# A change to a kernel

A Trainium2 kernel in raw Bass. Each change is traced through the code before it is run; then its result is given, and at the end why.

## The inputs

From the reference program:

~~~python
D_MODEL = 1024
BATCH = 1
SEQ = 512
DEPTH = 1
GRID_W = 64
CTX_LEN = 256
D_MIX = D_MODEL
GLA_WIDTH = D_MIX // 2
GLA_HEADS = 4
GLA_DV = GLA_WIDTH // GLA_HEADS
GLA_DK = GLA_DV // 2
GLA_QK = GLA_HEADS * GLA_DK
GLA_LOWRANK = 16
GLA_TAU = 16.0
GLA_CHUNK = 64
SC_WIDTH = D_MIX - GLA_WIDTH
D_FF = 2816
EPS = 1e-6
COL_K = 0
COL_V = COL_K + GLA_QK
COL_AF = COL_V + GLA_WIDTH
COL_AB = COL_AF + GLA_LOWRANK
COL_Q = COL_AB + GLA_LOWRANK
COL_OG = COL_Q + GLA_QK
COL_SB = COL_OG + GLA_WIDTH
COL_SC = COL_SB + SC_WIDTH
COL_SX = COL_SC + SC_WIDTH
D_IN = COL_SX + SC_WIDTH
POOL_WINDOWS = (2, 4, 8, 16)
N_POOL_GROUPS = len(POOL_WINDOWS)
POOL_WIDTH = D_MODEL
POOL_GROUP = POOL_WIDTH // N_POOL_GROUPS
HEAD_DIM = 64
N_Q_HEADS = D_MODEL // HEAD_DIM
N_KV_HEADS = 2
GQA_GROUP = N_Q_HEADS // N_KV_HEADS
WINDOW = 128
BLOCK = 128
ROPE_DIM = HEAD_DIM // 4
ROPE_THETA = 500000.0
Q_WIDTH = N_Q_HEADS * HEAD_DIM
KV_WIDTH = N_KV_HEADS * HEAD_DIM
CONV_WIDTH = 3
def setup_inputs(seed=0):
    out = dict(first_inputs(seed))
    for name, value in second_inputs(seed + 1).items():
        if name != "x":
            out[name + "_2"] = value
    return out
def setup_inputs(seed=0):
    import zlib
    import numpy as np
    out = dict(_drawn_inputs(seed))
    spreads = {}
    factors = {'b_af': 3.888,
     'b_ab': 5.084,
     'g_head': 3.786,
     'b_sc': 8.0,
     'b_cf': 8.0,
     'attn_norm_2': 2.886,
     'b_gate_2': 3.86,
     'q_norm_2': 8.0,
     'k_norm_2': 8.0,
     'sinks_2': 52.571,
     'conv_b_2': 5.133,
     'ffn_norm_2': 3.351}
    for name, (base, spread) in spreads.items():
        noise = np.random.default_rng([zlib.crc32(name.encode()), seed]).standard_normal(out[name].shape)
        drawn = base * np.exp(spread * noise) if base else spread * noise
        out[name] = jnp.asarray(drawn.astype(out[name].dtype))
    for name, factor in factors.items():
        out[name] = (out[name] * factor).astype(out[name].dtype)
    return out
~~~

## The kernel

This version passes the check below. Parts that the changes do not touch are left out, as marked.

~~~python
import concourse.bass as bass
from concourse import mybir
from contextlib import ExitStack
import numpy as np
F32 = mybir.dt.float32
F32R = mybir.dt.float32r
I32 = mybir.dt.int32
ALU = mybir.AluOpType
ACT = mybir.ActivationFunctionType
AX = mybir.AxisListType
P = 128
D = 1024
T = 512
TC = 256
KT = D // P
EPS = 1e-6
GH, DK, DV = 4, 64, 128
TAU = 16.0
CHUNKS = T // P
ALL_CHUNKS = (T + TC) // P
FF = 2816
FT = FF // P
# ... lines 23 to 25 left out
KV = 2
NQK = QH + KV
HALF_ROPE = 8
BLOCKS = T // P
POOL_WINDOWS = (2, 4, 8, 16)
COL_K, COL_V, COL_AF, COL_Q, COL_OG = 0, 256, 768, 800, 1056
# ... lines 32 to 91 left out
class Order:
    def __init__(self, engine, semaphore):
        self.engine, self.semaphore, self.count, self.loop = engine, semaphore, 0, None
    def done(self, instruction):
        instruction.then_inc(self.semaphore, 1)
        self.count += 1
    def wait(self):
        self.engine.wait_ge(self.semaphore, self.count if self.loop is None else self.loop[0] * self.loop[1] + self.count)
    def start(self, i, per_turn, turns):
        self.loop, self.base, self.turns = (i, per_turn), self.count, turns
    def end(self):
        assert self.count - self.base == self.loop[1], (self.count - self.base, self.loop[1])
        self.count, self.loop = self.base + self.loop[1] * self.turns, None
def build_program(nc, a, out):
    ctx = ExitStack()
    scope = [ctx]
    def sb(name, shape, dt=F32):
# ... lines 109 to 122 left out
    xT = sb("xT", [P, KT, T])
    small = sb("small", [P, 96])
# ... lines 125 to 131 left out
    mod = sb("mod", [P, 48, 2])
    scale_in = sb("scale_in", [P, 3, KT])
# ... lines 134 to 137 left out
    token_root, token_rinv = token_stat[:, 0], token_stat[:, 1]
# ... lines 139 to 145 left out
    H = region(32, [("h_hi", [P, KT, T], F32R), ("h_lo", [P, KT, T], F32R)], [("result", [P, BLOCKS, D], F32)],
               [("mo2", [P, KT, T], F32)])
    h_hi, h_lo, result, mo2 = H["h_hi"], H["h_lo"], H["result"], H["mo2"]
    N = region(14, [("norm_sq", [P, 2, T], F32), ("norm_acc", [P, T], F32), ("norm_root", [P, T], F32),
# ... lines 150 to 154 left out
    M = {}
# ... lines 156 to 187 left out
    norm_sq, norm_acc, norm_root, norm_rinv, norm_t, g_e, g_z, g_att, g_qe, ada_acc_1, kd, v2, pt_sb, share = N.values()
    hc_hi, hc_lo, ys_hi, ys_lo, p1, p2, yg_hi, yg_lo = (M[k] for k in (
        "hc_hi", "hc_lo", "ys_hi", "ys_lo", "p1", "p2", "yg_hi", "yg_lo"))
    x_tok, v_tok, B, mo, G, og, SS, ctxT, k_ctx, s_tmp, oT, ada = (M[k] for k in (
        "x_tok", "v_tok", "B", "mo", "G", "og", "SS", "ctxT", "k_ctx", "s_tmp", "oT", "ada"))
    ada_first, cond_wide = M["ada_first"], M["cond_wide"]
    par_rows, cond_rows, al, gw, c_sc, c_p, c_acc = (M[k] for k in ("par_rows", "cond_rows", "al", "gw", "c_sc", "c_p", "c_acc"))
    f_hi, f_lo, f_acc, f_act = (M[k] for k in ("f_hi", "f_lo", "f_acc", "f_act"))
    ada_acc = (M["ada_acc_0"], ada_acc_1) * 3 + (norm_root, norm_rinv)
    pl_hi, pl_lo, y2_hi, y2_lo, ya, qkv, rinv_2, ga, squares2, qT, kT, pw, rot, scores_sb = (M[k] for k in (
        "pl_hi", "pl_lo", "y2_hi", "y2_lo", "ya", "qkv", "rinv_2", "ga", "squares2", "qT", "kT", "pw", "rot", "scores_sb"))
    ps = ctx.enter_context(nc.psum_tensor("ps", [P, 8, 512], F32))
    ahead_hi, ahead_lo = (f_hi[:, k:k + 2, :].rearrange("p k t -> p (k t)") for k in (FT - 4, FT - 2))
    def const(name, n=1, rows=P):
        return cst[0:rows, CONST[name]:CONST[name] + n]
    def column(name, i=0, n=1):
        return par[:, bass.ds(PAR[name] + i, n)]
    LV = len(LEVELS)
# ... lines 206 to 215 stand in the diff
    PAR_LOADS += [("w_cf_a", 0, 110, row("w_cf")[0:110, :]), ("w_cf_b", 0, 88, row("w_cf")[110:198, :]),
                  ("conv_w_2_a", 0, 88, row("conv_w_2")[0:88, :]), ("conv_w_2_b", 0, 44, row("conv_w_2")[88:132, :])]
    PAR_DMAS = len(PAR_LOADS)
    sems = {}
    def S(name):
        if name not in sems:
            sems[name] = ctx.enter_context(nc.semaphore(name))
        return sems[name]
    def columns(w, first):
        return lambda i: (w[0:D, bass.ds(first + P * i, P)].rearrange("(k p) m -> p k m", p=P), KT)
# ... lines 226 to 236 left out
    w_in, w_in2 = a["w_in"], a["w_in_2"]
# ... lines 238 to 260 left out
    ADA_PAIRS, FIRST_SLOTS = 8, 5
# ... lines 262 to 273 left out
    def load_ada(engine, n):
        chunk, k = n // 4, 2 * (n % 4)
        place, loaded, _ = ada_place(n)
        engine.dma_start(place, a["w_ada"][k * P:(k + 2) * P, 2048 + 512 * chunk:2560 + 512 * chunk]
                         .rearrange("(k p) m -> p k m", p=P)).then_inc(loaded, 16)
    def pieces_after(u):
        first = {3: 0, 4: 5, 5: 9, 6: 9, 7: 13, 8: 21, 9: DOWN_FIRST}
        return range(first[u], first[u + 1]) if u in first and u + 1 in first else ()
    def load_par_rows(engine, half):
        engine.wait_ge(S("rows_cleared"), 1)
        for name, first, n, src in PAR_LOADS[half::2]:
            r = PAR[name] + first
            engine.dma_start(par_rows[r % P:r % P + n, r // P, :], src).then_inc(S("par_loaded"), 16)
    def squares_of(k):
        return (norm_root, norm_rinv[:, 0:2 * TC].rearrange("p (i t) -> p i t", i=2)) if k == 1 else (norm_acc, norm_sq)
    def stat_bank(k):
        return {1: 6, 3: 4, 5: 0}.get(k, 7)
# ... lines 291 to 297 stand in the diff
        return S("units_done"), FIRST[name] + len(DOWN_PIECES) * (m + 1)
    OUT_GROUPS = [(0, 4, t, t) for t in range(BLOCKS)] + [(4, 7, t, t) for t in range(BLOCKS)] + [(7, 8, 0, BLOCKS - 1)]
    OUT_BANKS = [7, 0, 1, 2, 3, 4, 5, 7, 0]
    def out_ready(m):
        return (S("units_done"), FIRST["out_g"] + m // 2 + 1) if m % 2 else (S("out_done"), m // 2 + 1)
    MIX_BANKS = [0, 2, 3, 1, 7, 4, 5, 6]
    CROSS_BANK, WEIGHED_BANK, SQUARE_BANK, MOMENT_BANK = MIX_BANKS[0:4]
    NORMED_BANKS = MIX_BANKS[6:8]
    weights_squared = small[:, 24:32]
    moment_columns = small[:, 72:74]
    twice_mean = small[:, 76:77]
    first_moment, second_moment = small[:, 40:44], small[:, 36:40]
    def moment(i):
        return ps[:, MOMENT_BANK, 0:2 * BLOCKS].rearrange("p (t i) -> p t i", i=2)[:, :, i]
    HEAD_PARTS = [slice(0, QH // 2), slice(QH // 2, QH), slice(QH, NQK)]
# ... lines 313 to 319 left out
        first = lambda step: min(2 * step, step + 3 * (16 - EARLY) - 4 * BLOCKS)
        return [(EARLY + i // 3, i % 3) for i in range(first(s), first(s + 1))]
    def gate_done_in(s):
        return next((tile for tile, part in gate_parts(s) if part == 2), None)
    def x_done(r, m):
# ... lines 325 to 334 stand in the diff
        def load_unit(u, slot, source):
            src, n = source
            if not isinstance(u, int) or u >= 4:
                sp.wait_ge(S("lo_split"), u - 3)
            used = n * src.shape[-1]
            sp.dma_start(raw[:, slot, 0:used].rearrange("p (k m) -> p k m", k=n), src).then_inc(raw_loaded[slot], 16)
        for i, name in enumerate(("c", "c_ctx")):
            sp.dma_start(cond_rows[KT * i:KT * (i + 1), :], row(name)).then_inc(S("cond_loaded"), 16)
# ... lines 343 to 360 stand in the diff
                if period == 1:
                    return source(turn * 4 + r)
                return source[r % period](turn * (4 // period) + r // period)
            if u0 + n <= FIRST["out_s"]:
                for i in range(n):
# ... lines 366 to 372 stand in the diff
                        load_ada(sp, n_piece)
                    if u0 + i == 4:
                        sp.dma_start(masks[:, :, :], a["masks"]).then_inc(S("masks_loaded"), 16)
                        sp.dma_start(head_norms[:, 0, :], a["q_norm_2"].partition_broadcast(P)).then_inc(S("heads_loaded"), 16)
                        sp.dma_start(head_norms[:, 1, :], a["k_norm_2"].partition_broadcast(P)).then_inc(S("heads_loaded"), 16)
                        sp.dma_start(sinks[:, :], a["sinks_2"].partition_broadcast(P)).then_inc(S("heads_loaded"), 16)
                        with nc.allow_non_contiguous_dma(reason="512 positions, tokens on partitions"):
                            sp.dma_start(positions[:, :], a["positions_2"].rearrange("(t p) -> p t", p=P)).then_inc(S("heads_loaded"), 16)
                continue
            if n == DOWN_UNITS:
                with sp.Fori(0, DOWN_UNITS // 12) as turn:
                    for r in range(12):
                        load_unit(turn * 12 + (u0 + r), (u0 + r) % 4, source(turn * 4 + r // 3, r % 3))
                continue
            if n >= 8:
                with sp.Fori(0, n // 4) as turn:
# ... lines 389 to 392 left out
        for n, (k0, k1, t0, t1) in enumerate(OUT_GROUPS):
            sp.wait_ge(S("result_copied"), n + 1)
# ... lines 395 to 397 left out
        sp.wait_ge(S("stored"), 16 * len(OUT_GROUPS))
    @block.gpsimd
    def _(pool):
        HEAD_COLUMNS = 16
        def split(u, slot, loads):
            pool.wait_ge(raw_loaded[slot], loads)
            if not isinstance(u, int) or u >= 2:
                pool.wait_ge(S("units_done"), u - 1)
            few = raw[:, slot, 0:HEAD_COLUMNS]
            pool.tensor_tensor(w_hi[:, slot % 2, 0:HEAD_COLUMNS], few, const("ones", HEAD_COLUMNS), ALU.mult).then_inc(S("hi_split"), 1)
# ... lines 408 to 440 left out
    def _(pe):
# ... lines 442 to 447 left out
        def channels(dst, slot, hi, lo, tiles=range(KT), first=0, last=KT - 1):
            for k in tiles:
                mm = triple(dst, w_hi[:, slot, k * P:(k + 1) * P], w_lo[:, slot, k * P:(k + 1) * P],
                            hi[:, k, :], lo[:, k, :], k == first, k == last)
            return mm
        def tokens(dst, slot, hi, lo, k, k_unit, width, t, first, last):
            return triple(dst, hi[:, k, t * P:(t + 1) * P], lo[:, k, t * P:(t + 1) * P],
                          w_hi[:, slot, k_unit * width:(k_unit + 1) * width],
                          w_lo[:, slot, k_unit * width:(k_unit + 1) * width], first, last)
        def two_units(u, i, banks, before=lambda at: None, lag=4):
            wait_unit(u)
            for at in range(KT + lag):
                before(at)
                for n in range(2):
# ... lines 462 to 464 left out
                    if n == 0:
                        pe.wait_ge(*h_done(i, k))
                    elif k == 0:
                        wait_unit(u + 1)
                    mm = channels(ps[:, banks[n], :], (u + n) % 2, h_hi, h_lo, [k])
# ... lines 470 to 480 stand in the diff
            pe.wait_ge(S("ada_added"), 8 * chunk + 8)
            bank = 1 if chunk < 6 else 0
            if chunk == 0:
                pe.wait_ge(S("proj_copied"), 8)
            for i in range(4):
                mm = nc.tensor.matmul(ps[:, bank, 4 * chunk + i:4 * chunk + i + 1], ada_acc[chunk][:, i * P:(i + 1) * P],
                                      const("ones"), start=True, stop=True)
            mm.then_inc(S("ada_out"), 1)
        def sum_squares(k, n):
            pe.wait_ge(S("norm_added"), added(k, ADDS[k]))
            whole = ADDS[k] == KT - 1
            acc = squares_of(k)[0]
            for t in range(n // P):
                mm = nc.tensor.matmul(ps[:, stat_bank(k), t:t + 1], acc[:, t * P:(t + 1) * P], const("mean"),
                                      start=(t == 0), stop=whole, skip_group_check=True)
            if not whole:
                pe.wait_ge(S("norm_squared"), squared(k, KT - 1))
                for t in range(n // P):
                    mm = nc.tensor.matmul(ps[:, stat_bank(k), t:t + 1], norm_sq[:, (KT - 1) % 2, t * P:(t + 1) * P], const("mean"),
                                          start=False, stop=True, skip_group_check=True)
            mm.then_inc(S("norm_ss"), 1)
        def spread(k, n, done):
            pe.wait_ge(S("norm_inverted"), SUMMED.index(k) + 1)
            for t in range(n // P):
                mm = nc.tensor.matmul(ps[:, stat_bank(k), t * P:(t + 1) * P], token_rinv[:, k, t:t + 1].broadcast_to([P, P]),
                                      const("ident", P), start=True, stop=True)
            mm.then_inc(S(done), 1)
        def moment_sums(src, i, cols, first=False):
# ... lines 509 to 517 left out
        def moment_columns_summed():
            pe.wait_ge(S("norm_added"), added(2, ADDS[2]))
# ... lines 520 to 522 left out
            pe.wait_ge(S("norm_squared"), squared(2, KT - 1))
            moment_sums(norm_sq[:, 1, :], 0, moment_columns).then_inc(S("norm_ss"), 1)
# ... lines 525 to 527 left out
            cross_sums(norm_t[:, 1, :], False).then_inc(S("norm_ss"), 1)
        def turn_inputs(ns):
            for n in ns:
                if n in (0, 4):
                    pe.wait_ge(S(f"x_loaded_{n // 4}"), 16)
                elif n == 8:
                    pe.wait_ge(S("par_loaded"), PAR_DMAS * 16)
                elif n == 10:
                    pe.wait_ge(S("ctx_loaded"), 16)
                if n >= 12:
                    pe.wait_ge(S("ctx_turned"), n - 11)
                elif n >= 4:
                    pe.wait_ge(S("turned_out"), {10: 7, 11: 10}.get(n, n - 3))
                for r in range(4):
                    if n < 8:
                        src = x_tok[:, r, n * P:(n + 1) * P]
                    elif n < 10:
                        if r == 3:
                            continue
                        src = par_rows[:, 3 * (n - 8) + r, :]
                    else:
                        k = 2 * (n - 10) + r // 2
                        src = x_tok[:, CHUNKS + r % 2, k * P:(k + 1) * P]
                    mm = nc.tensor.transpose(ps[:, TURN_BANKS[n], r * P:(r + 1) * P], src, const("ident", P))
# ... lines 552 to 564 stand in the diff
            .then_inc(S("cond_turned"), 1)
# ... lines 566 to 584 stand in the diff
                pe.wait_ge(S("gw_loaded"), 64)
            if c >= 2:
                pe.wait_ge(S("gate_min"), c - 1)
            nc.tensor.matmul(ps[:, 4 + c % 2, :], al[:, c * P:(c + 1) * P], gw[:, :], start=True, stop=True)\
                .then_inc(S("gates_mm"), 1)
        def sums(n):
# ... lines 591 to 594 left out
            else:
                pe.wait_ge(S("sums_copied"), n)
            for h in range(GH):
                for d, way in ((0, "upto"), (1, "from")):
# ... lines 599 to 636 stand in the diff
        channels(ps[:, 0, :], 0, h_hi, h_lo)
        gates(2)
        gates(3)
# ... lines 640 to 646 stand in the diff
            channels(ps[:, 3 + u, :], u % 2, h_hi, h_lo).then_inc(S("units_done"), 1)
            ada_sum(u - 3)
        pe.wait_ge(S("gate_min"), ALL_CHUNKS)
        for i in range(4):
            u = FIRST["v"] + i
            wait_unit(u)
            for kk in range(2):
                k = 2 * i + kk
                for t in range(ALL_CHUNKS):
                    if i == kk == 0 and t in (0, 4):
                        pe.wait_ge(S("proj_copied"), 4 if t == 0 else 12)
                    hi, lo, tt = (h_hi, h_lo, t) if t < CHUNKS else (hc_hi, hc_lo, t - CHUNKS)
                    mm = tokens(ps[:, 2 + t, :], u % 2, hi, lo, k, kk, 512, tt, k == 0, k == KT - 1)
                if kk == 1:
                    mm.then_inc(S("units_done"), 1)
                if 2 <= k < 8:
                    sums(k - 2)
                if k in (2, 4, 6, 7):
                    ada_sum({2: 2, 4: 3, 6: 4, 7: 5}[k])
        def branch(tile, part):
            n, half = part // 2, part % 2
            u = FIRST["branch"] + 4 * tile + n
            if half == 0:
                wait_unit(u)
                if tile >= 1:
                    done = (("gated_og", tile), ("branch_dve", 2 * tile), ("branch_act", 2 * tile), ("branch_dve", 2 * tile - 1))[n]
                    pe.wait_ge(S(done[0]), done[1])
                elif n == 0:
                    pe.wait_ge(S("sums_copied"), ALL_CHUNKS)
                elif n == 1:
                    pe.wait_ge(S("mod_ready"), 2)
# ... lines 678 to 680 left out
            if half:
                mm.then_inc(S("units_done"), 1)
# ... lines 683 to 755 left out
        def out_tile(name, m, hi, lo, ready, ks=range(4)):
# ... lines 757 to 856 left out
        def token_units(name, n_k, width, bank, first_wait, after=lambda i: None):
# ... lines 858 to 890 left out
        def turn_heads(n):
# ... lines 892 to 895 left out
            for r in range(4):
                src = qkv[:, n // 2, (4 * (n % 2) + r) * P:(4 * (n % 2) + r + 1) * P] if n < 8 else \
# ... lines 898 to 937 left out
        def scores(s):
# ... lines 939 to 944 left out
            for i in range(4):
                h = 4 * g + i
                rows = slice((h % 2) * HD, (h % 2) * HD + HD)
                dst = ps[:, 2 + i % 2, (i // 2) * 256 + (0 if n else P):(i // 2) * 256 + 256]
# ... lines 949 to 1011 left out
        for half in range(2):
# ... lines 1013 to 1046 left out
    def _(act):
        order = Order(act, S("scalar_order"))
        def activate(*args, **kw):
            return nc.scalar.activation(*args, **kw)
        act.dma_start(cst[:, 0:P], a["consts"][:, 0:P]).then_inc(S("consts_loaded"), 16)
        act.dma_start(cst[:, P:], a["consts"][:, P:]).then_inc(S("consts_loaded"), 16)
        def square(k, m, src, wait, n=T):
            wait(m)
            acc, buffers = squares_of(k)
            dst = buffers[:, m % 2, 0:n]
            if m == 0:
                if k >= 2:
                    act.wait_ge(S("norm_ss"), k)
                dst = acc[:, 0:n]
            elif m >= 3 and k == 2:
                act.wait_ge(S("weighed_added"), m - 1)
                act.wait_ge(S("norm_added"), added(k, m - 1))
            elif m >= 3:
                act.wait_ge(S("norm_added"), added(k, m - 2))
            activate(dst, src(m), ACT.Square).then_inc(S("norm_squared"), 1)
        def load_sqrt(i):
            activate(small[:, 82 + i:83 + i], const("one"), ACT.Sqrt).then_inc(S("table_loaded"), 1)
        def root(k, n=T):
# ... lines 1070 to 1118 stand in the diff
            for i in range(2):
                activate(p2[0:DK, 2 * j + i, :], ps[i * DK:(i + 1) * DK, bank, :], ACT.Copy).then_inc(S("proj_copied"), 1)
                activate(k_ctx[0:DK, 2 * j + i, :], ps[i * DK:(i + 1) * DK, bank + 1, 0:TC], ACT.Copy).then_inc(S("proj_copied"), 1)
        def gate_abs(c):
            act.wait_ge(S("gates_mm"), c + 1)
            activate(G[:, c, :], ps[:, 4 + c % 2, :], ACT.Abs).then_inc(S("gate_abs"), 1)
        act.wait_ge(S("units_done"), FIRST["low"] + 1)
        activate(al[0:32, 0:T], ps[0:32, 0, :], ACT.Copy).then_inc(S("low_copied"), 1)
        activate(al[0:32, T:T + TC], ps[0:32, 1, 0:TC], ACT.Copy).then_inc(S("low_copied"), 1)
# ... lines 1128 to 1136 left out
        for f, kw in ((ACT.Exp, {"scale": -1.0}), (ACT.Ln, {"bias": const("one")})):
            for i in range(2):
                ins = activate(G[:, 3 * i:3 * i + 3, :], G[:, 3 * i:3 * i + 3, :], f, **kw)
                if f == ACT.Exp:
                    order.done(ins)
                else:
                    ins.then_inc(S("gate_log"), 1)
            order.wait()
# ... lines 1145 to 1149 left out
        for j in range(2):
            act.wait_ge(S("units_done"), FIRST["q"] + j + 1)
# ... lines 1152 to 1178 left out
        for n in range(ALL_CHUNKS):
            if 2 <= n + 1 < ALL_CHUNKS:
                key_decay(n + 1)
            if n == 1:
                activate(small[:, 0:GH * ALL_CHUNKS].rearrange("p (h c) -> p h c", h=GH), dec[:, :, :], ACT.Exp,
                         scale=1.0 / TAU).then_inc(S("decay_ready"), 1)
# ... lines 1185 to 1202 left out
        def query_decay(c):
# ... lines 1204 to 1207 left out
            activate(g_qe[:, :].rearrange("p (h t) -> p h t", h=GH), B[:, :, c * P:(c + 1) * P], ACT.Exp,
                     scale=1.0 / TAU).then_inc(S("qe_decay"), 1)
# ... lines 1210 to 1286 left out
        def ffn_pair(i, up, j, s, n):
# ... lines 1288 to 1292 left out
            activate(f_acc[:, s, :], ps[:, 2 * s, :] if i == 0 else norm_t[:, s, :], ACT.Identity,
                     scale=column("w_cf_a", j + 4 * FT) if i == 0 else column("conv_w_2_b", j),
                     bias=column("b_cf" if i == 0 else "conv_b_2", j)).then_inc(S("centered"), 1)
            if i == 1:
                act.wait_ge(S("f_ready"), n + 1)
                act.wait_ge(S("up_scaled"), j * 2 + 2)
                activate(f_act[:, s, :], norm_sq[:, s, :], ACT.Identity, scale=column("conv_w_2_b", j + FT),
                         bias=column("conv_b_2", j + FT)).then_inc(S("centered_val"), 1)
# ... lines 1301 to 1362 left out
        def turned(n):
# ... lines 1364 to 1437 left out
        for m in range(KT):
            act.wait_ge(*x_done(2, m))
            activate(h_hi[:, m, :], xT[:, m, :], ACT.Copy, scale=column("ffn_norm_2", m)).then_inc(S("h_hi_ready"), 1)
            square(6, m, lambda m: xT[:, m, :], lambda m: act.wait_ge(*x_done(2, m)))
# ... lines 1442 to 1444 left out
        for n, (k0, k1, t0, t1) in enumerate(OUT_GROUPS):
            act.wait_ge(S("result_turned"), n + 1)
            used = (k1 - k0) * (t1 + 1 - t0) * P
            activate(result[:, t0:t1 + 1, k0 * P:k1 * P], ps[:, OUT_BANKS[n], 0:used].rearrange("p (t d) -> p t d", t=t1 + 1 - t0),
                     ACT.Copy).then_inc(S("result_copied"), 1)
    @block.vector
    def _(dve):
        order = Order(dve, S("vector_order"))
        vec = nc.vector
        vec.memset(cond_wide[:, :, :], 0.0).then_inc(S("cond_cleared"), 1)
        vec.memset(par_rows[:, :, :], 0.0).then_inc(S("rows_cleared"), 1)
        vec.memset(small[:, 80:81], 0.0).then_inc(S("f_hi_ready"), 2)
        vec.memset(small[:, 81:82], 0.0).then_inc(S("f_ready"), 2)
        def turned_out(n):
            dve.wait_ge(S("turned"), n + 1)
            bank = TURN_BANKS[n]
            if n < 8:
                dst, src = xT[:, n, :], ps[:, bank, :]
            else:
                dst, src = par[:, 3 * (n - 8) * P:3 * (n - 7) * P], ps[:, bank, 0:3 * P]
            vec.tensor_copy(dst, src).then_inc(S("turned_out"), 1)
        for n in range(8):
            turned_out(n)
        def add_squares(k, n=T):
            for m in range(1, ADDS[k] + 1):
                add_square(k, m, n)
        def add_square(k, m, n):
            dve.wait_ge(S("norm_squared"), squared(k, m))
            if m >= 2:
                dve.wait_ge(S("norm_added"), added(k, m - 1))
            acc, buffers = squares_of(k)
            vec.tensor_tensor(acc[:, 0:n], acc[:, 0:n], buffers[:, m % 2, 0:n], ALU.add).then_inc(S("norm_added"), 1)
# ... lines 1477 to 1542 stand in the diff
            dve.wait_ge(loaded, 16 * turns)
            chunk = n // 4
            acc = ada_acc[chunk][:, :]
            if n % 4 == 0 and 2 <= chunk < 6:
                dve.wait_ge(S("ada_out"), chunk - 1)
            for kk in range(2):
                k = 2 * (n % 4) + kk
                w, s = place[:, kk, :], cond[:, k, 0:1]
                if k == 0:
                    ins = vec.tensor_scalar(acc, w, s, None, ALU.mult)
                else:
                    dve.wait_ge(S("ada_added"), 2 * n + kk)
                    ins = vec.scalar_tensor_tensor(acc, w, s, acc, ALU.mult, ALU.add)
                ins.then_inc(S("ada_added"), 1)
        def late_bias(chunks, bank):
            dve.wait_ge(S("ada_out"), chunks.stop)
            cols = slice(4 * chunks.start, 4 * chunks.stop)
            order.done(vec.tensor_tensor(mod[:, 16 + cols.start:16 + cols.stop, 0], ps[:, bank, cols],
                                         column("b_ada", 16 + cols.start, cols.stop - cols.start), ALU.add))
            order.wait()
        def late_modulation():
# ... lines 1564 to 1570 stand in the diff
            order.wait()
        for c in range(ALL_CHUNKS):
            dve.wait_ge(S("gate_abs"), c + 1)
            vec.tensor_scalar(gate_min[:, c, :], ps[:, 4 + c % 2, :], 0.0, None, ALU.min).then_inc(S("gate_min"), 1)
# ... lines 1575 to 1582 left out
        for i in range(2):
            dve.wait_ge(S("gate_log"), i + 1)
            cs = slice(3 * i, 3 * i + 3)
# ... lines 1586 to 1589 left out
        def ends(cs):
            order.done(vec.tensor_copy(dec[0:DK, :, cs], Bc[0:DK, :, cs, P - 1]))
            order.done(vec.tensor_copy(dec[DK:P, :, cs], Bc[DK:P, :, cs, 0]))
            order.wait()
        def ke_offset(n, c):
            if n >= 2:
                dve.wait_ge(S("ke_ready"), n - 1)
            vec.tensor_tensor(g_e[:, n % 2, :].rearrange("p (h t) -> p h t", h=GH), Bc[:, :, c, :],
                              dec[:, :, c:c + 1].broadcast_to([P, GH, P]), ALU.subtract).then_inc(S("ke_offset"), 1)
        def ke(n, c):
# ... lines 1600 to 1603 left out
            if c >= CHUNKS:
                ins = vec.tensor_tensor(z, e, k_ctx[:, :, (c - CHUNKS) * P:(c - CHUNKS + 1) * P], ALU.mult)
            else:
                vec.tensor_tensor(z[0:DK], e[0:DK], p2[0:DK, :, c * P:(c + 1) * P], ALU.mult)
                ins = vec.tensor_tensor(z[DK:P], e[DK:P], p1[DK:P, :, c * P:(c + 1) * P], ALU.mult)
            ins.then_inc(S("ke_ready"), 1)
        def advance(rows, dst, src, c, add):
            for h in range(GH):
                cols = slice(h * P, (h + 1) * P)
                ins = vec.scalar_tensor_tensor(dst[rows, cols], src[rows, cols],
# ... lines 1614 to 1617 left out
        def state(n):
            new = ps[:, 5 + n % 2, :]
            dve.wait_ge(S("state_mm"), n + 1)
            if n == 1:
# ... lines 1622 to 1624 left out
                ins = advance(down, SS[:, 3, :], new, CHUNKS, SS[:, 3, :])
            else:
                dve.wait_ge(S("state_added"), n - 1)
                if n == 2:
                    ins = advance(down, SS[:, 2, :], SS[:, 3, :], 3, new)
                elif n == 3:
                    ins = advance(up, SS[:, 1, :], SS[:, 0, :], 0, new)
                elif n == 4:
                    ins = advance(down, SS[:, 1, :], SS[:, 2, :], 2, new)
                else:
                    ins = advance(up, SS[:, 2, :], SS[:, 1, :], 1, new)
# ... lines 1636 to 1687 left out
        def take(step):
# ... lines 1689 to 1695 left out
            for bank, side in ((4, 1), (5, 0)):
                dst = flat(g_att[:, :], n)[:, :, :, side, :]
                src = ps[:, bank, 0:256].rearrange("p (h b t) -> p h b t", h=GH, t=half)
                if n == 0:
                    ins = vec.tensor_copy(dst, src)
                else:
                    m = masks[:, n - 1, :].rearrange("p (b s t) -> p b s t", s=2, t=half)[:, :, side, :]
                    ins = vec.copy_predicated(dst, m.unsqueeze(1).broadcast_to([P, GH, P // (2 * half), half]), src)
# ... lines 1704 to 1959 left out
        turned = 2 * HALF_ROPE
# ... lines 1961 to 2172 left out
~~~

## The check

Each version is built for the chip and then run in the instruction-level simulator with its race detector on. The run must end, and the outputs must be finite and agree with the reference within bounds. A version can fail by a data race, a semaphore race, a deadlock, NaN or inf, wrong values, a read of memory that it has not written, or a refusal by the build. The simulator fills memory that was never written with NaN and refuses most reads of bytes that still belong to an earlier tile. The race detector takes semaphore waits and drains, with what follows from them, as order. Queue order serves between TensorE's matmuls and transposes, except in the row-tile case below; on another engine it does not order a compute instruction's write after an earlier compute instruction's read, whatever the distance. It also counts as data races, when nothing orders them, two engines on one PSUM bank and 32-partition quadrant, reads included; two matmuls from different row tiles of one tiling mode into one bank and quadrant; and two Pool instructions in which different Q7 cores both read or both write the same 16 partitions, the cores being counted from each operand's start partition. A wait on an engine's compute instruction covers its earlier compute instructions. Most reads of SBUF or PSUM bytes last written under another tensor's name are refused, padding included.

## Change 1, to the kernel above

~~~diff
--- before.py
+++ after.py
@@ -206,10 +206,12 @@
     def taken(step):
         return 2 * step + 2 + (step + 1) // LV
     TURN_BANKS = [0, 1, 6, 7, 0, 1, 6, 7, 0, 1, 6, 1, 6, 1]
-    PAIR_ORDER = [4, 5, 6, 7, 0, 1, 2, 3]
-    PAIR_BANKS = {4: 2, 5: 2, 6: 4, 7: 4, 0: 5, 1: 2, 2: 4, 3: 1}
-    ROW_PARTS = [(2, 0, 512), (4, 0, 512), (5, 0, 256), (2, 256, 512), (4, 0, 256), (1, 256, 512)]
-    ROW_BANKS = [3, 3, 5, 3, 4, 1]
+    PAIR_ORDER = [4, 0, 5, 1, 6, 2, 7, 3]
+    PAIR_BANKS = [4, 5] * 4
+    X, C = 0, 1
+    SCALED_ORDER = [(X, 0), (X, 1), (X, 2), (X, 3), (C, 0), (C, 1), (C, 2), (C, 3),
+                    (X, 4), (X, 5), (C, 4), (C, 5), (X, 6), (X, 7), (C, 6), (C, 7)]
+    NORMED_ORDER = [(i, 2 * j + r) for j in range(4) for i in (X, C) for r in range(2)]
     STATE_ORDER = [CHUNKS, CHUNKS + 1, 3, 0, 2, 1]
     row = lambda name: a[name].rearrange("(r p) -> r p", p=P)
     PAR_LOADS = [(n, 0, c, row(n)) for n, c in PAR_ROWS if n and n[:-2] not in ("w_cf", "conv_w_2") and n not in ("c", "c_ctx")]
@@ -291,7 +293,7 @@
     def squared(k, m):
         return KT * (k if k < 3 else k - 1) + m + 1
     SUMMED = [0, 1, 2, 3, 4, 5, 6]
-    ADDS = {0: 7, 1: 7, 2: 7, 3: 0, 4: 6, 5: 7, 6: 7}
+    ADDS = {0: 0, 1: 0, 2: 7, 3: 0, 4: 6, 5: 7, 6: 7}
     def added(k, n):
         return sum(ADDS[j] for j in SUMMED if j < k) + n
     def down_ready(name, m):
@@ -325,10 +327,20 @@
         if r == 0:
             return (S("x_ready_pool"), m) if m else (S("x_ready"), 1)
         return S("x_ready"), 1 + KT * (r - 1) + m + 1
+    def tile_count(i, m, order=NORMED_ORDER):
+        return order.index((i, m)) + 1 if i < 2 else KT * i + m + 1
     def h_done(i, m):
-        return S("h_ready"), KT * i + m + 1
+        return S("h_ready"), tile_count(i, m)
     def normed(m):
         return (norm_t, norm_sq)[(m // 2) % 2][:, m % 2, :]
+    def normed_in(i, m):
+        return (norm_acc, norm_root)[(m // 2) % 2][:, (m % 2) * TC:(m % 2 + 1) * TC] if i == C else normed(m)
+    def ada_row(i):
+        return v_tok[:, i // 2, (i % 2) * 256:(i % 2) * 256 + 256]
+    square_sums = small[:, 0:8].rearrange("p (i t) -> p i t", i=2)
+    ctx_square_sums = small[:, 8:12].rearrange("p (i t) -> p i t", i=2)
+    token_sums = small[:, 12:12 + CHUNKS]
+    ctx_token_sums = small[:, 16:18]
     block = ctx.enter_context(nc.Block())
     @block.sync
     def _(sp):
@@ -343,18 +355,17 @@
         for i in range(2):
             sp.dma_start(x_tok[:, 0:CHUNKS, 512 * i:512 * i + 512],
                          a["x"][:, 512 * i:512 * i + 512].rearrange("(t p) d -> p t d", p=P)).then_inc(S(f"x_loaded_{i}"), 16)
-        load_par_rows(sp, 1)
         for i, n in enumerate(PAIR_ORDER):
             if i >= FIRST_SLOTS:
                 sp.wait_ge(S("ada_first_used"), i - FIRST_SLOTS + 1)
             sp.dma_start(ada_first[:, i % FIRST_SLOTS, :, :], a["w_ada"][:, n * 2 * P:(n + 1) * 2 * P]
                          .rearrange("(k p) m -> p k m", p=P)).then_inc(ada_first_loaded[i % FIRST_SLOTS], 16)
-            if i == 3:
+            if i == 0:
+                load_par_rows(sp, 1)
+            elif i == 1:
                 load_unit(0, 0, columns(w_in, COL_AF)(0))
-            elif i == 5:
+                load_unit(1, 1, columns(w_in, COL_K)(0))
                 sp.dma_start(x_tok[:, CHUNKS:, :], a["ctx"].rearrange("(t p) d -> p t d", p=P)).then_inc(S("ctx_loaded"), 16)
-            elif i == 6:
-                load_unit(1, 1, columns(w_in, COL_K)(0))
         for name, n, period, source in PHASES:
             u0 = FIRST[name]
             def cut(turn, r):
@@ -366,7 +377,7 @@
                     if u0 + i >= 2:
                         load_unit(u0 + i, (u0 + i) % 4, cut(i // 4, i % 4))
                     if u0 + i == 3:
-                        sp.wait_ge(S("ada_turned"), 5)
+                        sp.wait_ge(S("ada_turned"), ADA_PAIRS)
                     for n_piece in pieces_after(u0 + i):
                         if n_piece >= PIECE_SLOTS:
                             sp.wait_ge(S("ada_added"), 2 * (n_piece - PIECE_SLOTS) + 2)
@@ -470,11 +481,12 @@
                     if k == KT - 1:
                         yield mm
         def ada_pair(i):
-            n = PAIR_ORDER[i]
             pe.wait_ge(ada_first_loaded[i % FIRST_SLOTS], 16 * (i // FIRST_SLOTS + 1))
+            if i >= 2:
+                pe.wait_ge(S("row_added"), i - 1)
             for t in range(KT):
                 j = t % 4
-                mm = nc.tensor.matmul(ps[32 * j:32 * j + 32, PAIR_BANKS[n], (n % 2) * 256:(n % 2) * 256 + 256], cond_wide[:, t, :],
+                mm = nc.tensor.matmul(ps[32 * j:32 * j + 32, PAIR_BANKS[i], 0:256], cond_wide[:, t, :],
                                       ada_first[:, i % FIRST_SLOTS, t, :], start=(t < 4), stop=(t >= 4), skip_group_check=True)
             mm.then_inc(S("ada_first_used"), 1)
         def ada_sum(chunk):
@@ -552,13 +564,10 @@
                 mm.then_inc(S("turned"), 1)
         def turn_row(i):
             pe.wait_ge(S("ada_rows"), i + 1)
-            if i == 3:
-                pe.wait_ge(S("mod_ready"), 1)
-            tiles = range(8 + 4 * i, 12 + 4 * i) if i < 2 else range(2 * (i - 2), 2 * (i - 2) + 2)
-            for r, m in enumerate(tiles):
-                mm = nc.tensor.matmul(ps[:, ROW_BANKS[i], 2 * m:2 * m + 2], v_tok[:, i, r * P:(r + 1) * P], const("pick", 2), start=True, stop=True)
-            if i >= 1:
-                mm.then_inc(S("ada_turned"), 1)
+            for r in range(2):
+                mm = nc.tensor.matmul(ps[:, PAIR_BANKS[i], 256 + 2 * r:258 + 2 * r], ada_row(i)[:, r * P:(r + 1) * P], const("pick", 2),
+                                      start=True, stop=True)
+            mm.then_inc(S("ada_turned"), 1)
         pe.wait_ge(S("consts_loaded"), 32)
         pe.wait_ge(S("cond_loaded"), 32)
         nc.tensor.transpose(ps[:, 5, 0:2 * KT], cond_rows[0:2 * KT, :], cst[0:2 * KT, CONST["ident"]:CONST["ident"] + 2 * KT])\
@@ -566,19 +575,13 @@
         turn_inputs(range(8))
         pe.wait_ge(S("cond_ready"), 2)
         ada_pair(0)
+        turn_inputs(range(8, 10))
+        turn_row(0)
+        pe.wait_ge(S("turned_out"), 10)
+        spread(0, T, "rinv_ready")
         ada_pair(1)
-        turn_inputs(range(8, 10))
-        sum_squares(0, T)
-        turn_row(0)
-        ada_pair(2)
-        spread(0, T, "rinv_ready")
-        ada_pair(3)
         turn_row(1)
-        ada_pair(4)
-        ada_pair(5)
-        turn_row(2)
-        turn_row(3)
-        turn_inputs(range(10, 12))
+        turn_inputs(range(10, 14))
         def gates(c):
             if c == 0:
                 pe.wait_ge(S("low_copied"), 2)
@@ -599,38 +602,62 @@
                     mm = nc.tensor.matmul(ps[d * DK:(d + 1) * DK, 0, h * P:(h + 1) * P],
                                           G[:, c, h * P + d * DK:h * P + (d + 1) * DK], const(way, P), start=True, stop=True)
             mm.then_inc(S("sums_mm"), 1)
-        pe.wait_ge(S("turned_out"), 10)
-        first = lambda n, k: channels(ps[:, 2 * n, :], n, h_hi, h_lo, [k])
+        def first(u, k):
+            pe.wait_ge(*h_done(X, k))
+            return channels(ps[:, 2 * u, :], u, h_hi, h_lo, [k])
+        def first_ctx(u, k):
+            pe.wait_ge(*h_done(C, k))
+            return channels(ps[:, 1 + 2 * u, 0:TC], u, hc_hi, hc_lo, [k])
         wait_unit(0)
-        for k in range(4):
-            if k == 2:
-                turn_inputs(range(12, 14))
-            pe.wait_ge(*h_done(0, k))
-            first(0, k)
-        ada_pair(6)
-        pe.wait_ge(S("ctx_turned"), 4)
-        ada_pair(7)
+        first(0, 0)
+        first(0, 1)
+        ada_pair(2)
         wait_unit(1)
         first(1, 0)
+        turn_row(2)
         first(1, 1)
-        sum_squares(1, TC)
+        pe.wait_ge(S("ctx_turned"), 4)
+        spread(1, TC, "rinv_ready")
+        ada_pair(3)
+        first_ctx(0, 0)
+        first_ctx(0, 1)
+        turn_row(3)
+        first(0, 2)
+        first(0, 3)
+        ada_pair(4)
+        first(1, 2)
         turn_row(4)
-        first(1, 2)
         first(1, 3)
-        for k in range(4, KT):
-            if k == 5:
-                turn_row(5)
-            elif k == KT - 1:
-                spread(1, TC, "rinv_ready")
-            pe.wait_ge(*h_done(0, k))
+        first_ctx(0, 2)
+        first_ctx(0, 3)
+        ada_pair(5)
+        first_ctx(1, 0)
+        first_ctx(1, 1)
+        turn_row(5)
+        for k in (4, 5):
             first(0, k)
+        first_ctx(0, 4)
+        first_ctx(0, 5)
+        ada_pair(6)
+        first(1, 4)
+        turn_row(6)
+        first(1, 5)
+        first_ctx(1, 2)
+        first_ctx(1, 3)
+        ada_pair(7)
+        first_ctx(1, 4)
+        first_ctx(1, 5)
+        turn_row(7)
+        for k in (6, 7):
+            first(0, k)
+        for k in (6, 7):
+            mm = first_ctx(0, k)
+        mm.then_inc(S("units_done"), 1)
+        for k in (6, 7):
             first(1, k)
-        for k in range(KT):
-            pe.wait_ge(*h_done(1, k))
-            for u, bank in ((0, 1), (1, 3)):
-                mm = channels(ps[:, bank, 0:TC], u, hc_hi, hc_lo, [k])
-                if k == KT - 1:
-                    mm.then_inc(S("units_done"), 1)
+        for k in (6, 7):
+            mm = first_ctx(1, k)
+        mm.then_inc(S("units_done"), 1)
         gates(0)
         gates(1)
         wait_unit(2)
@@ -640,7 +667,6 @@
         channels(ps[:, 1, 0:TC], 0, hc_hi, hc_lo).then_inc(S("units_done"), 1)
         gates(4)
         gates(5)
-        pe.wait_ge(S("mod_ready"), 1)
         pe.wait_ge(S("norm_scaled"), 2 * KT)
         for u in (3, 4):
             wait_unit(u)
@@ -1070,49 +1096,76 @@
             act.wait_ge(S("norm_ss"), k + 1)
             activate(token_root[:, k, 0:n // P], ps[:, stat_bank(k), 0:n // P], ACT.Sqrt, bias=const("eps")).then_inc(S("norm_rooted"), 1)
         def shifted(i, m, dst, shift, n=T):
-            act.wait_ge(S("norm_scaled"), KT * i + m + 1)
-            src = ps[:, NORMED_BANKS[m % 2], :] if i == 2 else normed(m)[:, 0:n]
+            act.wait_ge(S("norm_scaled"), tile_count(i, m, SCALED_ORDER))
+            src = ps[:, NORMED_BANKS[m % 2], :] if i == 2 else normed_in(i, m)
             activate(dst[:, m, :], src, ACT.Identity, bias=shift(m)).then_inc(S("h_hi_ready"), 1)
+        load_par_rows(act, 0)
         act.wait_ge(S("cond_cleared"), 1)
         act.wait_ge(S("cond_turned"), 1)
         for i in range(2):
             activate(cond_wide[:, :, i], ps[:, 5, KT * i:KT * (i + 1)], ACT.Silu).then_inc(S("cond_ready"), 1)
         act.wait_ge(S("cond_ready"), 1)
         activate(cond[:, :, 0], cond_wide[:, :, 0], ACT.Copy).then_inc(S("cond_kept"), 1)
-        load_par_rows(act, 0)
         def copy_row(i):
-            act.wait_ge(S("ada_first_used"), 2 * i + 2 if i < 2 else i + 3)
-            bank, first, end = ROW_PARTS[i]
-            activate(v_tok[:, i, 0:end - first], ps[:, bank, first:end], ACT.Copy).then_inc(S("ada_rows"), 1)
-        for m in range(KT):
-            square(0, m, lambda m: xT[:, m, :], lambda m: act.wait_ge(S("turned_out"), m + 1))
-        root(0)
-        for i in range(4):
-            copy_row(i)
+            act.wait_ge(S("ada_first_used"), i + 1)
+            activate(ada_row(i), ps[:, PAIR_BANKS[i], 0:256], ACT.Copy).then_inc(S("ada_rows"), 1)
+        def token_squares(sums, loaded, block, spare, inc):
+            for half in range(2):
+                act.wait_ge(S(loaded(half)), 16)
+                for t in range(sums.shape[-1]):
+                    activate(spare(half, t), x_tok[:, block + t, half * 512:half * 512 + 512], ACT.Square,
+                             accum_out=sums[:, half, t:t + 1]).then_inc(S("norm_squared"), inc)
+        def token_roots(k, sums):
+            act.wait_ge(S("norm_ss"), k + 1)
+            activate(token_root[:, k, 0:sums.shape[-1]], sums, ACT.Sqrt, scale=1.0 / D, bias=const("eps")).then_inc(S("norm_rooted"), 1)
+        def copy_ctx(i):
+            act.wait_ge(S("turned"), 11 + i)
+            activate(ctxT[:, 2 * i:2 * i + 2, :].rearrange("p k t -> p (k t)"), ps[:, TURN_BANKS[10 + i], :], ACT.Copy)\
+                .then_inc(S("ctx_turned"), 1)
         def x_shifted(m):
-            act.wait_ge(S("shift_ready"), m // 2 + 1)
-            shifted(0, m, h_hi, lambda m: mod[:, m, 0:1])
-        for m in range(4):
+            act.wait_ge(S("row_added"), 2 * (m // 2) + 2)
+            shifted(X, m, h_hi, lambda m: mod[:, m, 0:1])
+        def ctx_shifted(m):
+            act.wait_ge(S("row_added"), 2 * (m // 2) + 2)
+            shifted(C, m, hc_hi, lambda m: mod[:, m, 1:2], TC)
+        token_squares(square_sums, lambda half: f"x_loaded_{half}", 0, lambda half, t: mo2[:, 4 * half + t, :], 1)
+        act.wait_ge(S("norm_squared"), KT)
+        copy_row(0)
+        token_roots(0, token_sums)
+        copy_row(1)
+        x_shifted(0)
+        x_shifted(1)
+        token_squares(ctx_square_sums, lambda half: "ctx_loaded", CHUNKS, lambda half, t: (norm_acc[:, :], norm_root[:, :], norm_rinv[:, :], norm_sq[:, 0, :])[2 * half + t], 2)
+        copy_ctx(0)
+        copy_ctx(1)
+        copy_row(2)
+        token_roots(1, ctx_token_sums)
+        copy_ctx(2)
+        copy_ctx(3)
+        copy_row(3)
+        for m in (0, 1):
+            ctx_shifted(m)
+        for m in (2, 3):
             x_shifted(m)
-        for i in range(4):
-            act.wait_ge(S("turned"), 11 + i)
-            activate(ctxT[:, 2 * i:2 * i + 2, :].rearrange("p k t -> p (k t)"), ps[:, TURN_BANKS[10 + i], :], ACT.Copy).then_inc(S("ctx_turned"), 1)
-        for m in range(KT):
-            square(1, m, lambda m: ctxT[:, m, :], lambda m: act.wait_ge(S("ctx_turned"), m // 2 + 1), TC)
         copy_row(4)
-        x_shifted(4)
-        x_shifted(5)
-        root(1, TC)
+        for m in (2, 3):
+            ctx_shifted(m)
         copy_row(5)
-        x_shifted(6)
-        x_shifted(7)
+        for m in (4, 5):
+            x_shifted(m)
+        copy_row(6)
+        for m in (4, 5):
+            ctx_shifted(m)
+        copy_row(7)
+        for m in (6, 7):
+            x_shifted(m)
+        for m in (6, 7):
+            ctx_shifted(m)
         act.wait_ge(S("gw_cleared"), 2)
         gwv = gw[:, :].rearrange("r (h d e) -> r h d e", h=GH, d=2)
         for d, (w, b) in enumerate((("w_af", "b_af"), ("w_ab", "b_ab"))):
             act.dma_start(gwv[16 * d:16 * d + 16, :, d, :], a[w].rearrange("r (h e) -> r h e", h=GH)).then_inc(S("gw_loaded"), 16)
             act.dma_start(gwv[32:33, :, d, :], a[b].rearrange("(r h e) -> r h e", r=1, h=GH)).then_inc(S("gw_loaded"), 16)
-        for m in range(KT):
-            shifted(1, m, hc_hi, lambda m: mod[:, m, 1:2], TC)
         def copy_k(j):
             act.wait_ge(S("units_done"), FIRST["k"] + j + 1)
             bank = 2 - 2 * j
@@ -1477,66 +1530,83 @@
         def invert(k, n=T):
             dve.wait_ge(S("norm_rooted"), k + 1)
             vec.reciprocal(token_rinv[:, k, 0:n // P], token_root[:, k, 0:n // P]).then_inc(S("norm_inverted"), 1)
-        def scaled(i, m, src, scale, n, rinv):
+        def scaled(i, m):
             if m >= 4:
                 dve.wait_ge(*h_done(i, m - 4))
-            elif i == 1:
-                dve.wait_ge(*h_done(0, m + 4))
-            vec.scalar_tensor_tensor(normed(m)[:, 0:n], src(m), scale(m), rinv, ALU.mult, ALU.mult)\
-                .then_inc(S("norm_scaled"), 1)
-        def low_part(i, m, hi, lo, shift, n=T):
-            dve.wait_ge(S("h_hi_ready"), KT * i + m + 1)
-            vec.scalar_tensor_tensor(lo[:, m, :], normed(m)[:, 0:n], shift(m), hi[:, m, :].bitcast(F32),
+            dve.wait_ge(S("row_added"), 2 * (m // 2) + 1)
+            n = TC if i == C else T
+            vec.scalar_tensor_tensor(normed_in(i, m), (xT, ctxT)[i][:, m, :], scale_in[:, i, m:m + 1], ps[:, stat_bank(i), 0:n],
+                                     ALU.mult, ALU.mult).then_inc(S("norm_scaled"), 1)
+        def low_part(i, m):
+            hi, lo = ((h_hi, h_lo), (hc_hi, hc_lo))[i]
+            dve.wait_ge(S("h_hi_ready"), tile_count(i, m))
+            vec.scalar_tensor_tensor(lo[:, m, :], normed_in(i, m), mod[:, m, i:i + 1], hi[:, m, :].bitcast(F32),
                                      ALU.add, ALU.subtract).then_inc(S("h_ready"), 1)
-        def modulated(k, i, src, scale, shift, hi, lo, n=T):
-            dve.wait_ge(S("rinv_ready"), k + 1)
-            rinv = ps[:, stat_bank(k), 0:n]
-            for m in range(KT):
-                scaled(i, m, src, scale, n, rinv)
-                if m >= 1:
-                    low_part(i, m - 1, hi, lo, shift, n)
-            low_part(i, KT - 1, hi, lo, shift, n)
-        add_squares(0)
+        def tokens_summed(k, sums, dst):
+            dve.wait_ge(S("norm_squared"), KT * (k + 1))
+            vec.tensor_tensor(dst, sums[:, 0, :], sums[:, 1, :], ALU.add).then_inc(S("norm_ss"), 1)
+        def row(i):
+            dve.wait_ge(S("ada_turned"), i + 1)
+            first = 2 * PAIR_ORDER[i]
+            ins = vec.tensor_tensor(mod[:, first:first + 2, :], ps[:, PAIR_BANKS[i], 256:260].rearrange("p (m i) -> p m i", i=2),
+                                    column("b_ada", first, 2).unsqueeze(2).broadcast_to([P, 2, 2]), ALU.add)
+            if first >= KT:
+                order.done(ins)
+                order.wait()
+                k = first - KT
+                for which in (X, C):
+                    ins = vec.scalar_tensor_tensor(scale_in[:, which, k:k + 2], mod[:, first:first + 2, which], 1.0,
+                                                   column("g_pre_mix", k, 2), ALU.add, ALU.mult)
+                    if which == X:
+                        order.done(ins)
+            ins.then_inc(S("row_added"), 1)
+        tokens_summed(0, square_sums, token_sums)
         for n in range(8, 10):
             turned_out(n)
+        dve.wait_ge(S("turned_out"), 10)
+        row(0)
+        invert(0)
+        dve.wait_ge(S("rinv_ready"), 1)
+        scaled(X, 0)
+        scaled(X, 1)
+        row(1)
+        low_part(X, 0)
+        low_part(X, 1)
         vec.memset(gw[:, :], 0.0).then_inc(S("gw_cleared"), 1)
         vec.memset(al[32:33, :], 1.0).then_inc(S("gw_cleared"), 1)
-        invert(0)
-        def add_bias(tiles, bank):
-            return vec.tensor_tensor(mod[:, tiles, :], ps[:, bank, 2 * tiles.start:2 * tiles.stop].rearrange("p (m i) -> p m i", i=2),
-                                     column("b_ada", tiles.start, tiles.stop - tiles.start).unsqueeze(2)
-                                     .broadcast_to([P, tiles.stop - tiles.start, 2]), ALU.add)
-        dve.wait_ge(S("ada_turned"), 1)
-        order.done(add_bias(slice(8, 16), ROW_BANKS[0]))
-        order.wait()
-        for i in range(2):
-            ins = vec.scalar_tensor_tensor(scale_in[:, i, :], mod[:, 8:16, i], 1.0, column("g_pre_mix", 0, KT), ALU.add, ALU.mult)
-            if i == 0:
-                order.done(ins)
-        ins.then_inc(S("mod_ready"), 1)
-        dve.wait_ge(S("mod_ready"), 1)
-        dve.wait_ge(S("rinv_ready"), 1)
-        x_scaled = lambda m: scaled(0, m, lambda m: xT[:, m, :], lambda m: scale_in[:, 0, m:m + 1], T, ps[:, stat_bank(0), :])
-        for m in range(4):
-            x_scaled(m)
-        def shift_pair(m):
-            dve.wait_ge(S("ada_turned"), m // 2 + 2)
-            add_bias(slice(m, m + 2), ROW_BANKS[2 + m // 2]).then_inc(S("shift_ready"), 1)
-        x_low = lambda m: low_part(0, m, h_hi, h_lo, lambda m: mod[:, m, 0:1])
-        shift_pair(0)
-        shift_pair(2)
-        for m in range(4):
-            x_low(m)
-        for m in range(4, KT):
-            x_scaled(m)
-        add_squares(1, TC)
-        for m in range(4, KT, 2):
-            shift_pair(m)
-            x_low(m)
-            if m == 6:
-                invert(1, TC)
-            x_low(m + 1)
-        modulated(1, 1, lambda m: ctxT[:, m, :], lambda m: scale_in[:, 1, m:m + 1], lambda m: mod[:, m, 1:2], hc_hi, hc_lo, TC)
+        tokens_summed(1, ctx_square_sums, ctx_token_sums)
+        row(2)
+        scaled(X, 2)
+        scaled(X, 3)
+        invert(1, TC)
+        dve.wait_ge(S("rinv_ready"), 2)
+        scaled(C, 0)
+        scaled(C, 1)
+        low_part(C, 0)
+        low_part(C, 1)
+        row(3)
+        low_part(X, 2)
+        low_part(X, 3)
+        scaled(C, 2)
+        scaled(C, 3)
+        low_part(C, 2)
+        low_part(C, 3)
+        for j in (2, 3):
+            tiles = (2 * j, 2 * j + 1)
+            row(2 * j)
+            for m in tiles:
+                scaled(X, m)
+            if j == 3:
+                for m in tiles:
+                    scaled(C, m)
+            row(2 * j + 1)
+            for m in tiles:
+                low_part(X, m)
+            if j == 2:
+                for m in tiles:
+                    scaled(C, m)
+            for m in tiles:
+                low_part(C, m)
         gate_min = B[:, :, :].rearrange("p h t -> p (h t)").rearrange("p (c n) -> p c n", c=ALL_CHUNKS)
         def ada_piece(n):
             place, loaded, turns = ada_place(n)
@@ -1564,7 +1634,7 @@
             late_bias(slice(0, 6), 1)
             order.done(vec.tensor_tensor(gate_out[:, 0, :], mod[:, 16:24, 0], column("g_post_mix", 0, KT), ALU.mult))
             vec.scalar_tensor_tensor(scale_in[:, 2, :], mod[:, 32:40, 0], 1.0, column("g_pre_ffn", 0, KT), ALU.add, ALU.mult)\
-                .then_inc(S("mod_ready"), 1)
+                .then_inc(S("mod_ready"), 2)
         def ffn_gate():
             late_bias(slice(6, 8), 0)
             order.done(vec.tensor_tensor(gate_out[:, 1, :], mod[:, 40:48, 0], column("g_post_ffn", 0, KT), ALU.mult))
~~~

### Trace

1. Hunks in diff order.
 - Constants: `PAIR_ORDER = [4, 0, 5, 1, 6, 2, 7, 3]`, `PAIR_BANKS = [4, 5] * 4` now indexed by i; `SCALED_ORDER` and `NORMED_ORDER` are new.
 - `ADDS` for k = 0 and 1 becomes 0.
 - New helpers `tile_count`, `normed_in`, `ada_row`, and sum columns in `small[:, 0:18]`.
 - SP: parameter rows after pair 0; units 0, 1 and ctx after pair 1; `ada_turned` wait becomes 8.
 - PE: `ada_pair`, `turn_row` use banks 4/5; `sum_squares(0/1)` go; the matmuls of units 0 and 1 are interleaved with pairs and rows; one `mod_ready` wait goes.
 - ACT: squares with `accum_out` into `small`, spare outputs in `mo2` and norm buffers; new order of `copy_row`, `copy_ctx`, shifts.
 - DVE: `row`, `tokens_summed`, `scaled`, `low_part` reordered; the late `mod_ready` increment becomes 2.

2. Constants and row arithmetic. Pair i=0 is n=4, so `first = 8`, tiles 8 and 9, k=0: a scale row. Pair i=1 is n=0: shift tiles 0 and 1. Last, i=7 is n=3: shift tiles 6 and 7. So tile m needs `row_added` 2*(m//2)+1 for its scale and +2 for its shift, which `scaled` and the two shifted helpers wait for.

3. Do banks 4 and 5 collide? Pair 0 writes bank 4, columns 0:256. `copy_row(0)` reads after `ada_first_used` 1, `turn_row(0)` writes columns 256:260 after `ada_rows` 1, and `row(0)` reads after `ada_turned` 1. Pair 2 waits for `row_added` 1 before writing bank 4 again; pair 7 waits for 6, which is `row(5)`, the last reader of bank 5. The cond transpose in bank 5 is read out before `cond_ready` 2. The chain is closed by `pe.wait_ge(S("row_added"), i - 1)`.

4. Square sums. The x pass makes 2*4 increments of 1, total 8; the ctx pass makes 2*2 of 2, total 16, which `KT * (k + 1)` asks for. Columns 0:8, 8:12, 12:16 and 16:18 are disjoint. The `mo2` spare lies in the region with `h_hi`; ACT waits `norm_squared` for KT before it writes `h_hi`, so the bytes are rewritten in order. The ctx spares (`norm_acc`, `norm_root`, `norm_rinv`, `norm_sq[:, 0]`) are next written by DVE only after `tokens_summed(1)` has waited for 16. Added by the new `ADDS` values, `added(2, n)` starts at 0, consistent with no increments for k = 0 and 1.

5. Orders of counts. DVE issues `scaled` as X0 X1 X2 X3 C0 C1 C2 C3 X4 X5 C4 C5 X6 X7 C6 C7: that is `SCALED_ORDER`. `low_part` runs X0 X1 C0 C1 X2 X3 C2 C3 X4 X5 C4 C5 X6 X7 C6 C7: `NORMED_ORDER`. ACT shifts follow the same order. Buffers have a period of 4 tiles and `scaled` waits on `h_done(i, m - 4)`, so reuse is ordered.

6. Statistic banks. Bank 7 gets the x spread after `turned_out` 10; bank 6 gets the ctx spread after `ctx_turned` 4. Units 3 and 4 write banks 6 and 7 after `norm_scaled` 16. Ctx tiles in `ctxT` are written before `rinv_ready` 2, because PE waits for `ctx_turned` 4 ahead of that spread.

7. Does the four-engine interleave make progress? First trip: PE runs pair 0, turns 8 and 9, then `turn_row(0)`. ACT does `copy_row(0)` (used 1), `token_roots(0)`, `copy_row(1)` (used 2). DVE does `row(0)`, `invert(0)`; PE spreads, runs pair 1 and `turn_row(1)`. DVE `row(1)` gives `row_added` 2, ACT shifts X0 and X1, `h_ready` reaches 2. Nothing is stuck here.

8. Middle trip. PE: `first(0, 0)`, `first(0, 1)`, pair 2 (used 3), `first(1, 0)`, `turn_row(2)` behind ACT's `copy_row(2)`. ACT then does `token_roots(1)`, `copy_ctx(2)`, `copy_ctx(3)`, so PE passes `ctx_turned` 4, spreads after `invert(1)`, and runs pair 3 (used 4). ACT `copy_row(3)` and shifts C0, C1; PE's `first_ctx(0, 0)` needs `h_ready` 3 and gets it. `turn_row(3)` gives DVE `row(3)`; X2, X3 follow (`h_ready` 6). Pair 4 gives used 5, ACT `copy_row(4)`, then C2, C3 (`h_ready` 8), so `first_ctx(0, 2)` and `(0, 3)` pass. Each `copy_row` so far sits behind a pair that PE has already issued.

9. Next trip. PE runs pair 5 (used 6), `first_ctx(1, 0)`, `first_ctx(1, 1)`, `turn_row(5)` behind ACT's `copy_row(5)`. DVE `row(4)`, `scaled(X, 4)`, `scaled(X, 5)`, `row(5)`; ACT shifts X4 and X5; `low_part` raises `h_ready` to 10. PE's `first(0, 4)` and `first(0, 5)` need 9 and 10 and pass.

10. Now PE's next line is `first_ctx(0, 4)`, whose helper does `pe.wait_ge(*h_done(C, k))`. In `NORMED_ORDER` (C, 4) has index 10, so it waits for `h_ready` 11. That increment is `low_part(C, 4)`, which waits `h_hi_ready` 11, the shift of C4 on ACT. What stands before that shift on ACT? The list reads `copy_row(5)`, x_shifted 4 and 5, `copy_row(6)`, then `for m in (4, 5): ctx_shifted(m)`. And `copy_row(6)` starts with `act.wait_ge(S("ada_first_used"), i + 1)`, that is 7.

11. Who gives `ada_first_used` 7? Only `ada_pair` increments it, once per call, and the seventh call is `ada_pair(6)`. In PE's program it comes after `first_ctx(0, 4)` and `first_ctx(0, 5)`. So PE waits for DVE, DVE for ACT, ACT for PE. Could something else lift a count? The printed increments of `h_ready` and `h_hi_ready` up to here are those counted: 10 each, with DVE's `scaled(C, 4)` and `scaled(C, 5)` done and `low_part(C, 4)` stopped. The initial DVE memsets touch `f_hi_ready`, another semaphore. Waits on an engine's stream are taken in program order; the Trainium skill's architecture page gives each engine its own instruction stream and program counter, synchronised only by semaphores, so ACT cannot step past `copy_row(6)` to the shift.

12. Is the pair's data an alternative hold? SP loads pair 6 into slot 1 after `ada_first_used` 2, so the load is there; only PE's position holds it back. The cycle does not depend on timing.

13. Remaining places, briefly. SP waits for `ada_turned` 8, reached only after the stuck point; it merely joins the wait. `mod_ready` jumps to 2 at the late modulation, which the branch wait for 2 accepts; unprinted waits on it are left open. Units 0 and 1 increment `units_done` in PE order behind all their matmuls.

14. Weighing: no race was found ahead of the stall and counts match their orders. The circle PE `first_ctx(0, 4)` → DVE `low_part(C, 4)` → ACT `copy_row(6)` → PE `ada_pair(6)` is certain on every schedule, so the run is expected to stop with these engines waiting for each other.

Verdict before the run: it deadlocks (chance of passing: 3 in 100).

### Result

The version deadlocked.

~~~text
DeadlockException: Deadlock detected!
simulate(): machine quiescent with 26 timeline(s) still parked — deadlock:
  core 0 I-1103: parked on SemWait { wait: SyncWait { sync_type: semaphore, id: 141, ant_name: Some("h_ready"), wait_mode: sem_ge_imm, wait_value: Some(11), wait_reg: None }, receive_overhead_ns: 29 }
  core 0 I-6110: parked on SemWait { wait: SyncWait { sync_type: semaphore, id: 120, ant_name: Some("ada_first_used"), wait_mode: sem_ge_imm, wait_value: Some(7), wait_reg: None }, receive_overhead_ns: 8 }
  core 0 I-697: parked on SemWait { wait: SyncWait { sync_type: semaphore, id: 130, ant_name: Some("units_done"), wait_mode: sem_ge_imm, wait_value: Some(1), wait_reg: None }, receive_overhead_ns: 35 }
[cut]
~~~

## Trying a fix

Steps 10 and 11 found this fault: I-1103 is the PE wait for `h_ready` 11, and I-6110 is ACT's `copy_row(6)` waiting for `ada_first_used` 7. A repair must issue `ada_pair(6)` before `first_ctx(0, 4)`, as `ada_pair(4)` precedes `first_ctx(0, 2)`.

~~~diff
--- before.py
+++ after.py
@@ -637,7 +637,7 @@
         for k in (4, 5):
             first(0, k)
+        ada_pair(6)
         first_ctx(0, 4)
         first_ctx(0, 5)
-        ada_pair(6)
         first(1, 4)
         turn_row(6)
~~~

`ada_pair(6)` now needs only its loaded slot and `row_added` 5, which `row(4)` gives, so `copy_row(6)` passes and C4 and C5 raise `h_ready` to 12. Bank 4 keeps its guard, and pair 7 with `copy_row(7)` already stands in a workable order. No count changes. The remaining risk is a race or an aliased region in left-out lines that the stall hid, which leaves a pass likely but not sure. Chance of passing: 80 in 100.

The patched version passed the check.

The passed run confirms that PE's order closed the circle; the patched version was not run on a chip. The patch cures the fault, and every pair and row stays interleaved. It gives up issuing `first_ctx(0, 4)` and `first_ctx(0, 5)` ahead of the pair. "A repair must issue `ada_pair(6)` before `first_ctx(0, 4)`" is too strong: moving ACT's `ctx_shifted(4)` and `ctx_shifted(5)` ahead of `copy_row(6)` would open the circle too, untested.

## Why change 1 failed

The rule is that no wait may rest on an increment which its own engine issues later. It comes from the code's waits and the Trainium skill's architecture page. Before the change PE issued every `ada_pair` ahead of its first context matmul, so no pair stood behind a context tile.

A chip would hang too: no timing satisfies these waits (not run). The Trainium skill's debugging page lists unsatisfiable semaphore waits as a usual cause of hangs.

The trace in hindsight. Step 10 decided it, and step 11 closed the circle. Step 1 miscounts in passing: two `mod_ready` waits leave PE, the one in `turn_row` and the one before units 3 and 4, not one; the verdict does not rest on it. Step 10's index 10 is zero-based, which is why the count is 11.

Step 12 rightly sets the load aside: SP asks at most for `ada_first_used` 3 in the pair loop. Step 13 left unprinted waits on `mod_ready` open; the failing run stopped before the late modulation, and the patched version keeps that increment and passed. No second fault showed.

To carry over. When work on several engines is interleaved by hand, follow each new semaphore wait back through everything ahead of its producer on that producer's engine, and check that none of it needs an increment that the waiting engine issues later.
